# A change to a kernel

A Trainium2 kernel in Tile for eight cores. Each change is traced through the code before it is run; then its result is given, and at the end why.

## The inputs

From the reference program:

~~~python
D_MODEL = 2048
BATCH = 1
SEQ = 256
DEPTH = 2
N_EVEN = (DEPTH + 1) // 2
N_ODD = DEPTH // 2
DN_ALPHA = (2.0 * DEPTH) ** 0.25
DN_BETA = (8.0 * DEPTH) ** -0.25
LN_EPS = 1e-5
CS_BLOCK = 128
POOL_WIDTH = D_MODEL // 2
POOL_WINDOWS = (2, 4, 8, 16)
POOL_GROUPS = len(POOL_WINDOWS)
POOL_GROUP_DIM = POOL_WIDTH // POOL_GROUPS
SB_HEADS = 8
SB_HEAD_DIM = (D_MODEL - POOL_WIDTH) // SB_HEADS
SB_WIDTH = SB_HEADS * SB_HEAD_DIM
SB_BLOCK = 128
EVEN_IN = POOL_WIDTH + 3 * SB_WIDTH
EVEN_MIX = POOL_WIDTH + SB_WIDTH
SGU_WIDTH = D_MODEL
SGU_GROUPS = 8
SGU_GROUP_DIM = SGU_WIDTH // SGU_GROUPS
SGU_CHUNK = 128
ODD_IN = 2 * SGU_WIDTH
FFN_DIM = 5632
N_EXPERTS = 8
TOP_K = 2
EXPERT_DIM = 1408
kernel_name = 'hybrid_pool_stickbreak_sgu_moe_deepnorm'
_first_inputs = setup_float32
_narrow_inputs = setup_float32
~~~

The reference program's inputs, by name, type and shape, before any split over the cores:

~~~text
x: bfloat16 [1, 256, 2048]
even_w_in: bfloat16 [1, 2048, 4096]
even_pool_w: bfloat16 [1, 4, 256, 256]
even_pool_scale: bfloat16 [1, 1024]
even_w_out: bfloat16 [1, 2048, 2048]
even_ln1_g: bfloat16 [1, 2048]
even_ln1_b: bfloat16 [1, 2048]
even_ffn_w_gu: bfloat16 [1, 2048, 11264]
even_ffn_w_down: bfloat16 [1, 5632, 2048]
even_ln2_g: bfloat16 [1, 2048]
even_ln2_b: bfloat16 [1, 2048]
odd_w_in: bfloat16 [1, 2048, 4096]
odd_sgu_ln_g: bfloat16 [1, 2048]
odd_sgu_ln_b: bfloat16 [1, 2048]
odd_sgu_w: bfloat16 [1, 8, 128, 128]
odd_sgu_b: bfloat16 [1, 8, 128]
odd_w_out: bfloat16 [1, 2048, 2048]
odd_ln1_g: bfloat16 [1, 2048]
odd_ln1_b: bfloat16 [1, 2048]
odd_router: bfloat16 [1, 2048, 8]
odd_moe_w_gu: bfloat16 [1, 8, 2048, 2816]
odd_moe_w_down: bfloat16 [1, 8, 1408, 2048]
odd_ln2_g: bfloat16 [1, 2048]
odd_ln2_b: bfloat16 [1, 2048]
~~~

## The kernel

This version passes the check below. Parts that the changes do not touch are left out, as marked.

~~~python
import math
import numpy as np
from concourse import mybir
import concourse.bass as bass
BF = mybir.dt.bfloat16
F32 = mybir.dt.float32
I32 = mybir.dt.int32
ACT = mybir.ActivationFunctionType
ALU = mybir.AluOpType
AX = mybir.AxisListType
G8 = [list(range(8))]
ALPHA = 4.0 ** 0.25
EPS = 1e-5
NEG = -30000.0
A8 = ("core_a", "core_b", "hbm")
def input_shard_spec():
    return {
        "even_pool_w": (None, ("core_a", "core_b"), None, "hbm"),
        "even_pool_scale": (None, A8),
        "odd_sgu_ln_g": (None, A8),
        "odd_sgu_ln_b": (None, A8),
        "odd_sgu_w": (None, A8, None, None),
        "odd_sgu_b": (None, A8, None),
        "odd_moe_w_gu": (None, A8, None, None),
        "odd_moe_w_down": (None, A8, None, None),
    }
def _tables():
# ... lines 28 to 52 left out
    for r in range(8):
        oh[r, :, r] = 1.0
    return band.astype(bf), cf, cb, oh
def kernel(tc, ins, outs):
    nc = tc.nc
    V, S, P, T = nc.vector, nc.scalar, nc.gpsimd, nc.tensor
# ... lines 59 to 63 left out
    pid = nc.sync.partition_id()
    from contextlib import ExitStack
    es = ExitStack()
    cpool = es.enter_context(tc.sbuf_pool(name="const", bufs=1))
    wa = es.enter_context(tc.sbuf_pool(name="wa", bufs=1))
    wb = es.enter_context(tc.sbuf_pool(name="wb", bufs=11))
    ap_ = es.enter_context(tc.sbuf_pool(name="acts", bufs=1))
    pmm = es.enter_context(tc.psum_pool(name="pmm", bufs=2))
    pbig = es.enter_context(tc.psum_pool(name="pbig", bufs=4))
    psm = es.enter_context(tc.psum_pool(name="psm", bufs=2))
    def WA(name, n, off):
        return wa.tile([128, 16, n], BF, name=name, offset=off)
    def WB(name):
        return wb.tile([128, 2048], BF, name=name, tag="wb")
    SYNC, NOSYNC = mybir.DependencyClass.Sync, mybir.DependencyClass.NoSync
    def after(i, j, cls=NOSYNC):
        tc.add_manual_dep(i.ins, j.ins.name, mybir.DependencyInfo(cls, mybir.DependencyReason.DATA), reason="order")
    chain, pend = [], []
    DEPTH = 3
    def wload(us, out, in_, key=None):
        pend.append((us, out, in_, key))
    def emit(ev=None):
        us, out, in_, key = pend.pop(0)
        i = nc.sync.dma_start(out=out() if callable(out) else out, in_=in_)
        if us < .35:
            return 0
        if ev is not None:
            after(i, ev, SYNC)
        if len(chain) >= DEPTH:
            after(i, chain[-DEPTH], SYNC)
        if chain:
            after(i, chain[-1])
        chain.append(i)
        return us
    def loads(us, ev=None):
        while us > 0 and pend:
            us -= emit(ev)
            ev = None
    def need(key):
        while any(p[3] == key for p in pend):
            emit()
    x = ins["x"][0]
    cb = cpool.tile([128, 528], BF, name="cb")
    nc.scalar.dma_start(out=cb[:], in_=cb_d[:, :])
    ident, sel, trile, trilt, ones_b = cb[:, 0:128], cb[:, 128:144], cb[:, 144:272], cb[:, 272:400], cb[:, 400:528]
    xt0 = WB("xt0")
    xt1 = WB("xt1")
    nc.sync.dma_start(out=xt0[:], in_=x[0:128, :])
    nc.sync.dma_start(out=xt1[:], in_=x[128:256, :])
    win = ins["even_w_in"][0].rearrange("(c p) f -> p c f", p=128)
    wqk = []
    for i in range(4):
        t = WB(f"wqk{i}")
        v = t[:].rearrange("p (c f) -> p c f", c=4)
        for s_ in range(3):
            nc.sync.dma_start(out=v[:, :, s_ * 128:(s_ + 1) * 128], in_=win[:, 4 * i:4 * i + 4, bass.ds(pid * 128 + 1024 * (s_ + 1), 128)])
        wqk.append(v)
    cf = cpool.tile([128, 1088], F32, name="cf")
    nc.sync.dma_start(out=cf[:], in_=cf_d[:, :])
# ... lines 123 to 125 left out
    for i in range(2):
        t = WB(f"wp{i}")
        v = t[:].rearrange("p (c f) -> p c f", c=8)
        nc.sync.dma_start(out=v[:], in_=win[:, 8 * i:8 * i + 8, bass.ds((pid >> 1) * 256, 256)])
        wp.append(v)
    band = cpool.tile([128, 2, 256], BF, name="band")
    nc.sync.dma_start(out=band[:], in_=band_d[bass.ds(pid, 1)].rearrange("a p h t -> (a p) h t"))
    poolw = cpool.tile([128, 2, 128], BF, name="poolw")
    nc.sync.dma_start(out=poolw[:], in_=ins["even_pool_w"][0, 0].rearrange("(j p) d -> p j d", p=128))
    vrow = cpool.tile([128, 128], BF, name="vrow")
    prow = cpool.tile([16, 128], BF, name="prow")
# ... lines 137 to 141 left out
    brow = ap_.tile([128, 256], BF, name="brow", tag="brow")
    brz = ap_.tile([128, 512], BF, name="brz", tag="brz")
# ... lines 144 to 157 left out
    FJ = [(g, o, m) for g in range(2) for o, m in ((0, 128), (128, 128), (256, 96))]
    fd = [None] * 6
    lazy = {}
    def lz(key, mk, idx):
        def f():
            if key not in lazy:
                lazy[key] = mk()
            return idx(lazy[key])
        return f
    for j, (g, o, m) in enumerate(FJ):
        wload(1.59, lz(f"fd{j}", lambda j=j: WB(f"fd{j}"), lambda t, m=m: t[0:m, :]), ins["even_ffn_w_down"][0, bass.ds(pid * 704 + g * 352 + o, m), :], "fd")
    oh = cpool.tile([128, 8], F32, name="oh")
    wload(.1, oh[:], oh_d[bass.ds(pid, 1)].rearrange("a p e -> (a p) e"), "sm")
    rw = cpool.tile([128, 16, 8], BF, name="rw")
    wload(.9, rw[:], ins["odd_router"][0].rearrange("(c p) e -> p c e", p=128), "sm")
    sg = cpool.tile([128, 256], BF, name="sg")
    sb_ = cpool.tile([128, 256], BF, name="sb_")
    wload(.2, sg[:], ins["odd_sgu_ln_g"][0:1, :].broadcast_to([128, 256]), "sm")
    wload(.2, sb_[:], ins["odd_sgu_ln_b"][0:1, :].broadcast_to([128, 256]), "sm")
    sbs = cpool.tile([128, 128], BF, name="sbs")
    wload(.2, sbs[:], ins["odd_sgu_b"][0, 0:1, :].broadcast_to([128, 128]), "sm")
    sw = cpool.tile([128, 128], BF, name="sw")
    wload(.2, sw[:], ins["odd_sgu_w"][0, 0], "sm")
    for r in range(8):
        wload(.1, brow[16 * r:16 * r + 16, :], ins["odd_ln1_b"][0:1, r * 256:(r + 1) * 256].broadcast_to([16, 256]), "sm")
        wload(.1, brz[16 * r:16 * r + 16, :], ins["odd_ln2_b"][0:1, r % 4 * 512:(r % 4 + 1) * 512].broadcast_to([16, 512]), "sm")
    osrc = ins["odd_w_in"][0].rearrange("(c p) f -> p c f", p=128)
    for i in range(4):
        for u in range(2):
            wload(.8, lz(f"wodd{i}", lambda i=i: WB(f"wodd{i}"), lambda t, u=u: t[:].rearrange("p (c f) -> p c f", c=4)[:, :, u * 256:(u + 1) * 256]),
                  osrc[:, 4 * i:4 * i + 4, bass.ds(pid * 256 + u * 2048, 256)], "odd")
    for j in range(2):
        wload(1.59, lz(f"wodo{j}", lambda j=j: WB(f"wodo{j}"), lambda t: t[:]), ins["odd_w_out"][0, bass.ds(pid * 256 + j * 128, 128), :], "odd")
    MG = [(0, 256, 45056, 53248), (256, 256, 61440, 69632), (512, 256, 0, 8192), (1024, 384, 77824, 32768), (768, 256, 16384, 24576)]
    msrc = ins["odd_moe_w_gu"][0, 0].rearrange("(c p) f -> p c f", p=128)
    for f0, n, o0, o1 in MG:
        for c in range(0, 16, 4):
            for u in range(2):
                wload(.8 * n / 256, lz(f"mgu{f0}_{u}", lambda f0=f0, n=n, u=u, o=(o0, o1)[u]: WA(f"mgu{f0}_{u}", n, o), lambda t, c=c: t[:, c:c + 4, :]),
                      msrc[:, c:c + 4, u * 1408 + f0:u * 1408 + f0 + n], f"mgu{f0}")
    MJ = [(f0, f0 // 128 + k, k) for f0, n, _, _ in MG for k in range(n // 128)]
    for j in range(11):
        wload(1.59, lz(f"md{j}", lambda j=j: WB(f"md{j}"), lambda t: t[:]), ins["odd_moe_w_down"][0, 0, j * 128:(j + 1) * 128, :], "md")
    loads(6.5)
    flip = [0]
    def evac(out, in_):
        flip[0] ^= 1
        if flip[0]:
            return V.tensor_copy(out=out, in_=in_)
        return S.activation(out, in_, ACT.Copy)
    epst = cpool.tile([128, 1], F32, name="epst")
    V.memset(epst[:], EPS)
    nhalf = cpool.tile([128, 1], F32, name="nhalf")
    V.memset(nhalf[:], -0.5)
    one_c = cpool.tile([128, 1], F32, name="one_c")
    V.memset(one_c[:], 1.0)
    one1 = cpool.tile([1, 1], F32, name="one1")
    V.memset(one1[:], 1.0)
    LNEXP, SILU, GELU = "natural_log_exp_and_others", "silu_and_others", "gelu_apprx_tanh_and_others"
    def preload(name, prev=None, sync=None):
        i = S.preload_act_table_set(name)
        if prev is not None:
            after(i, prev)
        if sync is not None:
            after(i, sync, SYNC)
        return i
    def exchange(h, dst, src, **kw):
        with tc.collective(replica_groups=G8, shared_outs=[dst], sems=1, stream=f"s{h}") as cc:
            cc.remote_dma_broadcast_einops(dst, src, remote_sem=cc.sems[0], **kw)
            cc.wait_inc(cc.sems[0], 16, acquire=[dst])
    def rs(h, part, recv):
        exchange(h, recv, part, rearrange="R (S a) f -> S (R a) f", sizes={"a": 16})
    def ag(h, dst, src):
        exchange(h, dst, src, repeat="R p f -> S p R f")
    def bc_tok(ap):
        return ap.unsqueeze(1).broadcast_to([128, 16, 16])
    def bc_ch(ap):
        return ap.unsqueeze(2).broadcast_to([128, 16, 16])
    def bc2(ap, n):
        return ap.unsqueeze(1).broadcast_to([128, 16, n])
    def stats(xr, sq, nm, n, wide=False):
        st = ap_.tile([128, 4 * n if wide else 2 * n], F32, name=f"st{nm}", tag=f"st{nm[1:]}w" if wide else f"st{nm[1:]}")
        for s_, t in enumerate((xr, sq)):
            if wide:
                o = st[:].rearrange("p (s h b a) -> p s h b a", s=2, b=2, a=16)[:, s_, :, 0, :]
                V.tensor_reduce(out=o, in_=t.rearrange("p c (h a) -> p h a c", a=16), axis=AX.X, op=ALU.add)
            else:
                V.tensor_reduce(out=st[:, s_ * n:(s_ + 1) * n], in_=t.rearrange("p c a -> p a c"), axis=AX.X, op=ALU.add)
        return st
    def colstats(st, xr, nm, n, dep=None, wide=False):
        pst = psm.tile([128, n + 4], F32, name=f"pst{nm}", tag="sm")
        rows = 128 if wide else n
        if wide:
            H = n // 16
            sv = st[:].rearrange("p (s h b a) -> p s h b a", s=2, h=H, b=2)
            V.tensor_copy(out=sv[:, :, :, 1, :], in_=sv[:, :, :, 0, :])
            for q in range(4):
                h = q * H // 4
                T.matmul(pst[32 * q:32 * q + 32, n:n + 2], lhsT=st[:, h * 32:h * 32 + 32], rhs=cboth, start=True, stop=True)
                T.matmul(pst[32 * q:32 * q + 32, n + 2:n + 3], lhsT=st[:, 32 * (H + h):32 * (H + h) + 32], rhs=cneg, start=True, stop=True)
            T.matmul(pst[:, 0:n], lhsT=meanm, rhs=sv[:, 0, :, 0, :], start=True, stop=True)
        else:
            T.matmul(pst[0:n, n:n + 2], lhsT=st[:, 0:n], rhs=cboth, start=True, stop=True)
            T.matmul(pst[0:n, n + 2:n + 3], lhsT=st[:, n:2 * n], rhs=cneg, start=True, stop=True)
            T.matmul(pst[:, 0:n], lhsT=meanm, rhs=st[:, 0:n], start=True, stop=True)
        k = ap_.tile([128, 8], F32, name=f"ks{nm}", tag=f"ks{nm[1:]}")
        V.tensor_copy(out=k[0:rows, 0:3], in_=pst[0:rows, n:n + 3])
        V.scalar_tensor_tensor(out=k[0:rows, 3:4], in0=k[0:rows, 0:1], scalar=k[0:rows, 1:2], in1=epst[0:rows, :], op0=ALU.mult, op1=ALU.add)
        ie = V.tensor_scalar(out=k[0:rows, 4:5], in0=k[0:rows, 2:3], scalar1=k[0:rows, 3:4], scalar2=EPS, op0=ALU.add, op1=ALU.max)
        ip = P.tensor_tensor(out=k[0:rows, 5:6], in0=k[0:rows, 4:5], in1=nhalf[0:rows, :], op=ALU.pow)
        if dep is not None:
            after(ip, dep)
        ix = V.tensor_tensor(out=xr, in0=xr, in1=bc2(pst[:, 0:n], n), op=ALU.subtract)
        after(ix, ie)
        return k, k[0:rows, 5:6], k[0:rows, 4:5]
    class Norm:
        def __init__(self, nm, lk, own_in, own_out):
            self.nm, self.lk, self.own_in, self.own = nm, lk, own_in, own_out
            self.hall = [None, None]
            self.gk, self.bk = vt[:, 32 * lk:32 * lk + 16], vt[:, 32 * lk + 16:32 * lk + 32]
        def front(self, h, recv, wide=False):
            nm = f"{self.nm}{h}"
            xr = ap_.tile([128, 16, 16], F32, name=f"xr{nm}", tag=f"xr{h}")
            sq = ap_.tile([128, 16, 16], F32, name=f"sq{nm}", tag=f"sq{h}")
            px = psm.tile([128, 16, 16], F32, name=f"px{nm}", tag="sm")
            for c in range(16):
                T.matmul(px[:, c, :], lhsT=recv[:, c * 128:(c + 1) * 128], rhs=sel, start=True, stop=True)
            V.scalar_tensor_tensor(out=xr[:], in0=self.own_in[:, h], scalar=ALPHA, in1=px[:], op0=ALU.mult, op1=ALU.add)
            S.activation(sq[:], xr[:], ACT.Square)
            return xr, stats(xr[:], sq[:], nm, 16, wide)
        def replicate(self, h, rc):
            dg = ap_.tile([16, 16], F32, name=f"dg{self.nm}{h}", tag=f"dg{h}")
            V.tensor_scalar(out=dg[:], in0=id32[0:16, 0:16], scalar1=rc, scalar2=None, op0=ALU.mult)
            pr = psm.tile([128, 16], F32, name=f"pr{self.nm}{h}", tag="sm")
            T.matmul(pr[:], lhsT=ones[0:16, :], rhs=dg[:], start=True, stop=True)
            return pr
        def dmajor(self, h, recv, quota, dep=None):
            nm = self.nm
            xr, st = self.front(h, recv)
            yield
            k, rc, ve = colstats(st, xr[:], f"{nm}{h}", 16, dep)
            V.tensor_tensor(out=xr[:], in0=xr[:], in1=bc_ch(self.gk), op=ALU.mult)
            yield
            pr = self.replicate(h, rc)
            V.tensor_tensor(out=xr[:], in0=xr[:], in1=bc_tok(pr[:]), op=ALU.mult)
            obf = ap_.tile([128, 16, 16], BF, name=f"obf{nm}{h}", tag=f"obf{h}")
            iob = V.tensor_tensor(out=obf[:], in0=xr[:], in1=bc_ch(self.bk), op=ALU.add)
            hall = ap_.tile([128, 8, 16, 16], BF, name=f"hall{nm}{h}", tag=f"hall{h}")
            ag(h, hall[:].rearrange("p r c a -> p r (c a)"), obf[:].rearrange("p c a -> p (c a)"))
            loads(quota, iob)
            V.tensor_tensor(out=self.own[:, h], in0=xr[:], in1=bc_ch(self.bk), op=ALU.add)
            self.hall[h] = hall
            yield
        def routed(self, h, recv, quota, dep=None, rdy=None):
            nm = self.nm
            xr, st = self.front(h, recv, True)
            yield
            k, rc, ve = colstats(st, xr[:], f"{nm}{h}", 16, dep, True)
            xb = ap_.tile([128, 4, 2, 2, 16], BF, name=f"xb{nm}{h}", tag=f"obf{h}")
            xrv = xr[:].rearrange("p (q b k) a -> p q b k a", q=4, b=2)
            gkv = self.gk.rearrange("p (q b k) -> p q b k", q=4, b=2)
            for kk in range(2):
                V.tensor_tensor(out=xb[:, :, kk], in0=xrv[:, :, :, kk, :], in1=gkv[:, :, :, kk].unsqueeze(3).broadcast_to([128, 4, 2, 16]), op=ALU.mult)
            yield
            pl = psm.tile([16, 8], F32, name=f"pl{h}", tag="sm")
            for c in range(16):
                T.matmul(pl[:], lhsT=xb[:, c // 4, c % 2, c // 2 % 2, :], rhs=rw[:, c, :], start=c == 0, stop=c == 15)
            pf = pbig.tile([128, 256], F32, name=f"pf{nm}{h}", tag="big")
            for kk in range(2):
                for q in range(4):
                    T.matmul(pf[32 * q:32 * q + 32, kk * 128:(kk + 1) * 128], lhsT=xb[:, q, kk].rearrange("p b a -> p (b a)"), rhs=ident, start=True, stop=True)
            tm = ap_.tile([128, 256], BF, name=f"tm{nm}{h}", tag=f"m{h}")
            lg = ap_.tile([16, 40], F32, name=f"lg{h}")
            V.scalar_tensor_tensor(out=lg[:, 0:8], in0=pl[:], scalar=rc[0:16], in1=bw[:], op0=ALU.mult, op1=ALU.add)
            V.max(out=lg[:, 8:16], in_=lg[:, 0:8])
            V.tensor_scalar(out=lg[:, 16:17], in0=lg[:, 8:9], scalar1=lg[:, 9:10], scalar2=None, op0=ALU.subtract)
            self.tanh = S.activation(lg[:, 17:18], lg[:, 16:17], ACT.Tanh, scale=0.5)
            itm = V.scalar_tensor_tensor(out=tm[:], in0=pf[:], scalar=rc, in1=brow[:], op0=ALU.mult, op1=ALU.add)
            V.tensor_scalar(out=lg[:, 18:19], in0=lg[:, 17:18], scalar1=-0.5, scalar2=0.5, op0=ALU.mult, op1=ALU.add)
            V.tensor_scalar(out=lg[:, 32:40], in0=lg[:, 0:8], scalar1=lg[:, 8:9], scalar2=lg[:, 17:18], op0=ALU.is_equal, op1=ALU.mult)
            V.tensor_scalar(out=lg[:, 24:32], in0=lg[:, 0:8], scalar1=lg[:, 9:10], scalar2=lg[:, 18:19], op0=ALU.is_ge, op1=ALU.mult)
            gt = ap_.tile([16, 8], F32, name=f"gt8{h}")
            V.tensor_tensor(out=gt[:], in0=lg[:, 24:32], in1=lg[:, 32:40], op=ALU.add)
            all_ = ap_.tile([128, 2064], BF, name=f"htm{nm}{h}", tag=f"hall{h}")
            with tc.collective(replica_groups=G8, shared_outs=[all_[:]], sems=1, stream=f"s{h}") as cc:
                if rdy is not None:
                    for sg_ in cc.barrier_signals:
                        tc.add_manual_dep(sg_, rdy.ins.name, mybir.DependencyInfo(NOSYNC, mybir.DependencyReason.DATA), reason="order")
                n = 0
                n += cc.remote_dma_broadcast_einops(all_[:, 0:2048].rearrange("p (r f) -> p r f", r=8), tm[:].rearrange_multi_partition("(r a) f -> r a f", r=8), remote_sem=cc.sems[0], repeat="R r a f -> S (R a) r f")
                n += cc.remote_dma_broadcast_einops(all_[:, 2048:2064].bitcast(F32), gt[:], remote_sem=cc.sems[0], repeat="R a f -> S (R a) f")
                cc.wait_inc(cc.sems[0], n, acquire=[all_[:]])
            self.hall[h] = all_
            if quota:
                loads(quota, itm)
            V.tensor_tensor(out=xr[:], in0=xr[:], in1=bc_ch(self.gk), op=ALU.mult)
            yield
            pr = self.replicate(h, rc[0:16])
            V.tensor_tensor(out=xr[:], in0=xr[:], in1=bc_tok(pr[:]), op=ALU.mult)
            V.tensor_tensor(out=self.own[:, h], in0=xr[:], in1=bc_ch(self.bk), op=ALU.add)
            yield
    preload(LNEXP)
    xT = [ap_.tile([128, 16, 128], BF, name=f"xT{h}", tag=f"hc{h}") for h in range(2)]
    for h, xt in enumerate((xt0, xt1)):
        for b in range(2):
            pt = pbig.tile([128, 8, 128], BF, name=f"pt{h}{b}", tag="big")
# ... lines 364 to 366 left out
    qk = ap_.tile([128, 2, 256], BF, name="qk", tag="u0")
    pqs = [[(psm if j else pmm).tile([128, 128], F32, name=f"pq{j}{h}", tag="sm" if j else "mm") for h in range(2)] for j in range(2)]
    pvs = [pbig.tile([128, 128], F32, name=f"pv{h}", tag="big") for h in range(2)]
# ... lines 370 to 379 left out
    vv = ap_.tile([128, 2, 128], BF, name="vv", tag="x1")
    for h in range(2):
        evac(vv[:, h, :], pvs[h][:])
    zz = psm.tile([128, 384], F32, name="zz", tag="sm")
    T.matmul(zz[:, 0:256], lhsT=qk[:, 1, 0:128], rhs=qk[:, 0, :], start=True, stop=True)
    T.matmul(zz[:, 256:384], lhsT=qk[:, 1, 128:256], rhs=qk[:, 0, 128:256], start=True, stop=True)
    zs = ap_.tile([128, 384], F32, name="zs", tag="g0")
    V.scalar_tensor_tensor(out=zs[:], in0=zz[:], scalar=1.0 / math.sqrt(128.0), in1=amask, op0=ALU.mult, op1=ALU.add)
    sp = ap_.tile([128, 384], F32, name="sp", tag="g1")
    ex = ap_.tile([128, 384], F32, name="ex", tag="oneg")
# ... lines 390 to 392 left out
    V.scalar_tensor_tensor(out=sp[:], in0=zs[:], scalar=0.0, in1=ex[:], op0=ALU.max, op1=ALU.add)
    ss = psm.tile([128, 384], F32, name="ss", tag="sm")
# ... lines 395 to 398 left out
    V.tensor_tensor(out=zs[:], in0=zs[:], in1=ss[:], op=ALU.subtract)
    aa = ap_.tile([128, 384], BF, name="aa", tag="x0")
    ilast = S.activation(aa[:], zs[:], ACT.Exp)
    pp = ap_.tile([128, 2, 256], BF, name="pp", tag="u1")
    for h in range(2):
        ppp = pbig.tile([128, 256], F32, name=f"ppp{h}", tag="big")
# ... lines 405 to 407 left out
    mixT = ap_.tile([128, 2, 256], BF, name="mixT", tag="m1")
    dT = ap_.tile([128, 2, 256], BF, name="dT", tag="m0")
    pd = psm.tile([128, 2, 256], F32, name="pd", tag="sm")
# ... lines 411 to 414 left out
    V.tensor_copy(out=dT[:], in_=pd[:])
    vt = cpool.tile([128, 129], F32, name="vt")
    pvt = psm.tile([128, 130], BF, name="pvt", tag="sm")
    T.transpose(pvt[:, 0:128], vrow[:], ident)
    T.transpose(pvt[:, 128:129], prow[0:1, :], ident[0:1, 0:1])
    V.tensor_copy(out=vt[:], in_=pvt[:, 0:129])
    py = pmm.tile([128, 256], F32, name="py", tag="mm")
    for j in range(2):
        T.matmul(py[:], lhsT=poolw[:, j, :], rhs=dT[:, j, :], start=j == 0, stop=j == 1)
    V.tensor_scalar(out=mixT[:, 0, :], in0=py[:], scalar1=vt[:, 128:129], scalar2=None, op0=ALU.mult)
    pov = pmm.tile([128, 256], F32, name="pov", tag="mm")
# ... lines 426 to 428 left out
    V.tensor_copy(out=mixT[:, 1, :], in_=pov[:])
    vtb = cpool.tile([128, 16, 16], BF, name="vtb")
    P.tensor_copy(out=vtb[:], in_=bc_ch(vt[:, 80:96]))
    own = ap_.tile([128, 2, 16, 16], F32, name="own")
    po = psm.tile([128, 16, 32], BF, name="po", tag="sm")
# ... lines 434 to 436 left out
        V.tensor_copy(out=own[:, h], in_=po[:, :, h * 16:(h + 1) * 16])
    def out_proj(h, lhs_list, rhs_list, nm, quota, hook=None):
        part = ap_.tile([128, 2064], BF, name=f"part{nm}{h}", tag=f"part{h}")
        n = len(lhs_list)
        pb = [pbig.tile([128, 512], F32, name=f"pb{nm}{h}{q}", tag="big") for q in range(4)]
# ... lines 442 to 448 left out
        recv = ap_.tile([128, 2048], BF, name=f"recv{nm}{h}", tag=f"recv{h}")
# ... lines 450 to 453 left out
    ownB = ap_.tile([128, 2, 16, 16], F32, name="ownB")
    na = Norm("a", 0, own, ownB)
    nb = Norm("b", 1, ownB, own)
    nn = Norm("c", 2, own, ownB)
# ... lines 458 to 465 left out
    actT = ap_.tile([128, 11, 256], BF, name="actT", tag="actT")
    def gu(h, j, hook=None):
        g, o, m = FJ[j]
        pg = pmm.tile([128, 2, 128], F32, name=f"pgf{h}{j}", tag="mm")
# ... lines 470 to 474 left out
        sl = ap_.tile([128, 128], F32, name=f"slf{h}{j}", tag=f"u{j % 2}")
        isl = S.activation(sl[0:m, :], pg[0:m, 0, :], ACT.Silu)
        after(isl, pre)
        V.tensor_tensor(out=actT[0:m, j, h * 128:(h + 1) * 128], in0=sl[0:m, :], in1=pg[0:m, 1, :], op=ALU.mult)
        return isl
    def fdown(h):
        need("fd")
        return out_proj(h, [actT[0:FJ[j][2], j, h * 128:(h + 1) * 128] for j in range(6)], [lazy[f"fd{j}"][0:FJ[j][2]] for j in range(6)], "b", (9, 2.4)[h])
    def wou(c):
        return lazy[f"wodd{c // 4}"][:, (c % 4) * 512:(c % 4) * 512 + 512]
    pus, vgs, balls, uTs = {}, {}, {}, {}
    def sgu_copy(h):
        hc = ap_.tile([128, 16, 128], BF, name=f"hc{h}", tag=f"hc{h}")
        for q in range(4):
            o = hc[:, 4 * q:4 * q + 4].rearrange("p c (r a) -> p c r a", a=16)
            i = nb.hall[h][:, :, 4 * q:4 * q + 4].rearrange("p r c a -> p c r a")
            if q == 3:
                S.activation(o, i, ACT.Copy)
            else:
                V.tensor_copy(out=o, in_=i)
        return hc
    def sgu_u(h, j):
        if j == 0:
            pus[h] = pmm.tile([128, 2, 128], F32, name=f"pu{h}", tag="mm")
        for c in range(16):
            T.matmul(pus[h][:, j, :], lhsT=wou(c)[:, j * 128:(j + 1) * 128], rhs=nb.hall[h][:, :, c, :], start=c == 0, stop=c == 15)
        if j == 1:
            uTs[h] = ap_.tile([128, 2, 128], F32, name=f"uT{h}", tag=f"u{h}")
            i = S.activation(uTs[h][:], pus[h][:], ACT.Gelu_apprx_tanh)
            after(i, pre)
            return i
    def sgu_v(h, hc):
        pvv = pmm.tile([128, 256], F32, name=f"pvv{h}", tag="mm")
        for c in range(16):
            T.matmul(pvv[:], lhsT=hc[:, c, :], rhs=wou(c)[:, 256:512], start=c == 0, stop=c == 15)
        vg = ap_.tile([128, 256], F32, name=f"vg{h}", tag=f"g{h}")
        after(S.activation(vg[:], pvv[:], ACT.Gelu_apprx_tanh), pre)
        bst = ap_.tile([128, 6], F32, name=f"bst{h}")
        ibs = V.bn_stats(out=bst[:], in_=vg[:])
        ball = ap_.tile([128, 8, 6], F32, name=f"ball{h}")
        ag(h, ball[:], bst[:])
        loads(2.4, ibs)
        iv = V.tensor_tensor(out=vg[:], in0=vg[:], in1=sg[:], op=ALU.mult)
        vgs[h], balls[h] = vg, ball
        return iv
    mvs = {}
    def sgu_mixa(h):
        ball = balls[h]
        mv = ap_.tile([128, 2], F32, name=f"mv{h}")
        V.bn_aggr(out=mv[:], in_=ball[:].rearrange("p r f -> p (r f)"))
        rst2 = ap_.tile([128, 1], F32, name=f"rst2{h}")
        V.tensor_scalar(out=rst2[:], in0=mv[:, 1:2], scalar1=EPS, scalar2=None, op0=ALU.add)
        ip = P.tensor_tensor(out=rst2[:], in0=rst2[:], in1=nhalf[:], op=ALU.pow)
        mvs[h] = mv, rst2
        return ip
    def sgu_mixb(h):
        vg = vgs[h]
        mv, rst2 = mvs[h]
        V.tensor_scalar(out=mv[:, 1:2], in0=mv[:, 0:1], scalar1=rst2[:], scalar2=-1.0, op0=ALU.mult, op1=ALU.mult)
        cc_ = ap_.tile([128, 256], F32, name=f"cc{h}", tag=f"m{h}")
        V.scalar_tensor_tensor(out=cc_[:], in0=sg[:], scalar=mv[:, 1:2], in1=sb_[:], op0=ALU.mult, op1=ALU.add)
        vln = ap_.tile([128, 256], BF, name=f"vln{h}", tag=f"vln{h}")
        V.scalar_tensor_tensor(out=vln[:], in0=vg[:], scalar=rst2[:], in1=cc_[:], op0=ALU.mult, op1=ALU.add)
        pm = psm.tile([128, 2, 128], F32, name=f"pm{h}", tag="sm")
        for j in range(2):
            T.matmul(pm[:, j, :], lhsT=vln[:, j * 128:(j + 1) * 128], rhs=wT[:], start=True, stop=True)
        return pm
    def sgu_mixc(h, pm):
        uT = uTs[h]
        tmp = ap_.tile([128, 2, 128], F32, name=f"mt{h}", tag=f"m{h}")
        V.tensor_tensor(out=tmp[:], in0=pm[:], in1=sbs[:].unsqueeze(1).broadcast_to([128, 2, 128]), op=ALU.add)
        mx = ap_.tile([128, 2, 128], BF, name=f"mx{h}", tag=f"x{h}")
        V.tensor_tensor(out=mx[:], in0=tmp[:], in1=uT[:], op=ALU.mult)
        return mx
    def sgu_out(h, mx, hook=None):
        return out_proj(h, [mx[:, j, :] for j in range(2)], [lazy["wodo0"], lazy["wodo1"]], "c", 2.4, hook)
# ... lines 551 to 558 left out
    next(lb0)
    gu(1, 3, lambda: next(lb0))
    gu(1, 4)
    need("sm")
    pw = psm.tile([128, 128], BF, name="pw", tag="sm")
    T.transpose(pw[:], sw[:], ident)
    wT = ap_.tile([128, 128], BF, name="wT")
    V.tensor_tensor(out=wT[:], in0=pw[:], in1=trile, op=ALU.mult)
    pbw = psm.tile([16, 8], F32, name="pbw", tag="sm")
    for c in range(16):
        T.matmul(pbw[:], lhsT=vtb[:, c, :], rhs=rw[:, c, :], start=c == 0, stop=c == 15)
    bw = cpool.tile([16, 8], F32, name="bw")
    V.tensor_copy(out=bw[:], in_=pbw[:])
    need("odd")
    hc = sgu_copy(0)
    isl = gu(1, 5)
    r1 = fdown(1)
    sgu_u(0, 0)
    pre = preload(GELU, prev=isl)
    iv = sgu_v(0, hc)
    lb1 = nb.dmajor(1, r1, 3.2, iv)
    next(lb1)
    sgu_u(0, 1)
    next(lb1)
    next(lb1)
    sgu_mixa(0)
    pm = sgu_mixb(0)
# ... lines 586 to 589 left out
    ipw = sgu_mixa(1)
    sgu_u(1, 0)
    sgu_u(1, 1)
    lc0 = nn.routed(0, r0, 3.2, iv, ipw)
    pm = sgu_mixb(1)
    next(lc0)
    mx = sgu_mixc(1, pm)
    r1 = sgu_out(1, mx, lambda: next(lc0))
    next(lc0)
    pre = preload(SILU, prev=nn.tanh)
    lc1 = nn.routed(1, r1, 3.2)
    gates = []
    oneg = ap_.tile([128, 2, 256], BF, name="oneg", tag="oneg")
    ohT = ap_.tile([128, 2, 2, 128], BF, name="ohT", tag="ohT")
    actF = actT
    actT = ap_.tile([128, 11, 256], BF, name="actT2", tag="actT")
    sls = [ap_.tile([128, 128], F32, name=f"slm{j}", tag=f"u{j}") for j in range(2)]
    pgm = [pmm.tile([128, 2, 128], F32, name=f"pgm{j}", tag="mm") for j in range(2)]
    for j in range(2):
        V.memset(pgm[j][:], 0.0)
        V.memset(sls[j][:], 0.0)
    cnt0 = ap_.tile([128, 1], F32, name="cntz")
    R = {}
    def route(h):
        htm = nn.hall[h]
        jk = ap_.tile([128, 8], F32, name=f"jk{h}")
        gt = ap_.tile([128, 1], F32, name=f"gt{h}")
        V.tensor_tensor(out=jk[:], in0=htm[:, 2048:2064].bitcast(F32), in1=oh[:], op=ALU.mult)
        V.tensor_reduce(out=gt[:], in_=jk[:], axis=AX.X, op=ALU.add)
        mkb = ap_.tile([128, 1], BF, name=f"mkb{h}")
        mk = ap_.tile([128, 1], F32, name=f"mk{h}")
        V.tensor_scalar(out=mkb[:], in0=gt[:], scalar1=0.0, scalar2=None, op0=ALU.is_gt)
        V.tensor_scalar(out=mk[:], in0=gt[:], scalar1=0.0, scalar2=None, op0=ALU.is_gt)
        pp_ = psm.tile([128, 2], F32, name=f"ppos{h}", tag="sm")
        T.matmul(pp_[:, 0:1], lhsT=trilt, rhs=mkb[:], start=True, stop=True)
        T.matmul(pp_[:, 1:2], lhsT=ones_b, rhs=mkb[:], start=True, stop=True)
        pos = ap_.tile([128, 2], F32, name=f"pos{h}")
        V.tensor_copy(out=pos[:], in_=pp_[:])
        cnt = ap_.tile([1, 4], I32, name=f"cnt{h}")
        V.tensor_scalar(out=cnt[:, 0:1], in0=pos[0:1, 1:2], scalar1=1.0, scalar2=None, op0=ALU.max)
        onel = ap_.tile([128, 128], BF, name=f"onel{h}", tag=f"x{h}")
        V.tensor_scalar(out=onel[:], in0=iota[:, 0:128], scalar1=pos[:, 0:1], scalar2=mk[:], op0=ALU.is_equal, op1=ALU.mult)
        if h == 0:
            V.tensor_copy(out=cnt[:, 1:2], in_=pos[0:1, 1:2])
            V.tensor_copy(out=cnt0[:], in_=pos[:, 1:2])
            R["off"] = V.value_load(cnt[0:1, 1:2], min_val=0, max_val=128)
        else:
            c2 = ap_.tile([1, 1], F32, name="c2")
            V.tensor_tensor(out=c2[:], in0=pos[0:1, 1:2], in1=cnt0[0:1, :], op=ALU.add)
            V.tensor_scalar(out=c2[:], in0=c2[:], scalar1=128.5, scalar2=511.0, op0=ALU.is_ge, op1=ALU.mult)
            V.tensor_scalar(out=cnt[:, 1:2], in0=c2[:], scalar1=1.0, scalar2=None, op0=ALU.add)
        R[h] = (htm, gt, mk, pos, cnt, onel)
        gates.append(gt)
    def gather(h):
        htm, gt, mk, pos, cnt, onel = R[h]
        hg = ap_.tile([128, 16, 128], BF, name=f"hg{h}", tag=f"hc{h}")
        for q in range(4):
            pgt = pbig.tile([128, 4, 128], F32, name=f"pgt{h}{q}", tag="big")
            for k in range(4):
                c = q * 4 + k
                T.matmul(pgt[:, k, :], lhsT=htm[:, c * 128:(c + 1) * 128], rhs=onel[:], start=True, stop=True)
            evac(hg[:, q * 4:q * 4 + 4, :], pgt[:])
        regs = {}
        for nm, eng in (("T", T), ("S", S)):
            n = eng.value_load(cnt[0:1, 0:1], min_val=1, max_val=128)
            r0 = eng.shape_register(h)
            eng.move_shape([r0], [[(1, n)]])
            regs[nm] = r0
        R["hg", h], R["regs", h] = hg, regs
    def onehots(h):
        htm, gt, mk, pos, cnt, onel = R[h]
        if h == 0:
            V.tensor_scalar(out=oneg[:, 0, :], in0=iota, scalar1=pos[:, 0:1], scalar2=mk[:], op0=ALU.is_equal, op1=ALU.mult)
        else:
            V.tensor_tensor(out=pos[:, 0:1], in0=pos[:, 0:1], in1=cnt0[:], op=ALU.add)
            V.tensor_scalar(out=oneg[:, 1, :], in0=iota, scalar1=pos[:, 0:1], scalar2=mk[:], op0=ALU.is_equal, op1=ALU.mult)
            bregs = {}
            for nm, eng in (("T", T), ("S", S), ("V", V)):
                n = eng.value_load(cnt[0:1, 1:2], min_val=1, max_val=512)
                r0 = eng.shape_register(2)
                eng.move_shape([r0], [[(1, n)]])
                bregs[nm] = r0
            R["bregs"] = bregs
        pot = psm.tile([128, 2, 128], BF, name=f"pot{h}", tag="sm")
        for b in range(2):
            T.transpose(pot[:, b, :], oneg[:, h, b * 128:(b + 1) * 128], ident)
        V.tensor_copy(out=ohT[:, :, h, :], in_=pot[:])
    def mgu_block(h, t):
        f0, j, kk = MJ[t]
        need(f"mgu{f0}")
        pg, hg, regs = pgm[t % 2], R["hg", h], R["regs", h]
        for u in range(2):
            for c in range(16):
                T.matmul(pg[:, u, :].shape_from_register(regs["T"]), lhsT=lazy[f"mgu{f0}_{u}"][:, c, kk * 128:(kk + 1) * 128],
                         rhs=hg[:, c, :].shape_from_register(regs["T"]), start=c == 0, stop=c == 15)
        sl = sls[t % 2]
        isl = S.activation(sl[:].shape_from_register(regs["S"]), pg[:, 0, :].shape_from_register(regs["S"]), ACT.Silu)
        after(isl, pre)
        o = actT[:, j, 0:128] if h == 0 else actT[:, j, bass.ds(R["off"], 128)]
        V.tensor_tensor(out=o, in0=sl[:], in1=pg[:, 1, :], op=ALU.mult)
    next(lc1)
    next(lc1)
    route(0)
    gather(0)
    next(lc1)
    mgu_block(0, 0)
    mgu_block(0, 1)
    mgu_block(0, 2)
    mgu_block(0, 3)
    mgu_block(0, 4)
    route(1)
    mgu_block(0, 5)
    next(lc0)
    gather(1)
    mgu_block(0, 6)
    onehots(0)
    mgu_block(0, 7)
    next(lc1)
    mgu_block(0, 8)
    mgu_block(0, 9)
    mgu_block(0, 10)
    V.memset(actT[:, :, 128:256], 0.0)
    mgu_block(1, 0)
    onehots(1)
    loads(99)
    bregs = R["bregs"]
    for t in range(1, 11):
        mgu_block(1, t)
        if t == 3:
            y1 = ap_.tile([128, 2048], BF, name="y1", tag="hall1")
            V.memset(y1[:], 0.0)
    y0 = ap_.tile([128, 2048], BF, name="y0", tag="hall0")
    rB, sB, vB = bregs["T"], bregs["S"], bregs["V"]
    parts = [ap_.tile([128, 2064], BF, name=f"partd{h}", tag=f"part{h}") for h in range(2)]
    recvs = [ap_.tile([128, 2048], BF, name=f"recvd{h}", tag=f"recv{h}") for h in range(2)]
    need("md")
    md = [lazy[f"md{j}"] for j in range(11)]
    def down(q):
        cs = slice(q * 512, (q + 1) * 512)
        pd0 = pbig.tile([128, 512], F32, name=f"pd0{q}", tag="big")
        for i in range(11):
            T.matmul(pd0[:], lhsT=actT[:, i, 0:128], rhs=md[i][:, cs], start=i == 0, stop=i == 10)
        evac(y0[:, cs], pd0[:])
        pd1 = pbig.tile([128, 512], F32, name=f"pd1{q}", tag="big")
        for i in range(11):
            T.matmul(pd1[:].shape_from_register(rB), lhsT=actT[:, i, 128:256], rhs=md[i][:, cs].shape_from_register(rB), start=i == 0, stop=i == 10)
        if q % 2:
            V.tensor_copy(out=y1[:, cs].shape_from_register(vB), in_=pd1[:].shape_from_register(vB))
        else:
            S.activation(y1[:, cs].shape_from_register(sB), pd1[:].shape_from_register(sB), ACT.Copy)
    def scatter(q):
        cs = slice(q * 512, (q + 1) * 512)
        for h in range(2):
            pb = (pmm if h else psm).tile([128, 512], F32, name=f"pbs{h}{q}", tag="mm" if h else "sm")
            T.matmul(pb[:], lhsT=ohT[:, 0, h, :], rhs=y0[:, cs], start=True, stop=False)
            T.matmul(pb[:].shape_from_register(rB), lhsT=ohT[:, 1, h, :], rhs=y1[:, cs].shape_from_register(rB), start=False, stop=True)
            if h:
                V.tensor_scalar(out=parts[h][:, cs], in0=pb[:], scalar1=gates[h][:], scalar2=None, op0=ALU.mult)
            else:
                S.activation(parts[h][:, cs], pb[:], ACT.Copy, scale=gates[h][:])
        if q % 2:
            ds = slice((q - 1) * 512, (q + 1) * 512)
            for h in range(2):
                rs(h, parts[h][:, ds], recvs[h][:, ds])
# ... lines 754 to 759 left out
    xr = ap_.tile([128, 16, 32], F32, name="xrz", tag="hc0")
    sq = ap_.tile([128, 16, 32], F32, name="sqz", tag="hc1")
    for d in range(2):
        sl = slice(d * 8, (d + 1) * 8)
        px = psm.tile([128, 8, 2, 16], F32, name=f"pxz{d}", tag="sm")
        for h in range(2):
            for c in range(8):
                T.matmul(px[:, c, h, :], lhsT=recvs[h][:, (d * 8 + c) * 128:(d * 8 + c + 1) * 128], rhs=sel, start=True, stop=True)
            V.scalar_tensor_tensor(out=xr[:, sl, h * 16:(h + 1) * 16], in0=ownB[:, h, sl], scalar=ALPHA, in1=px[:, :, h, :], op0=ALU.mult, op1=ALU.add)
        S.activation(sq[:, sl], xr[:, sl], ACT.Square)
    st = stats(xr[:], sq[:], "zz", 32, True)
    k, rc, ve = colstats(st, xr[:], "zz", 32, None, True)
    xb = ap_.tile([128, 2, 2, 4, 2, 16], BF, name="xbz", tag="actT")
    for h in range(2):
        for qq in range(2):
            V.tensor_tensor(out=xb[:, h, qq].rearrange("p k b a -> p b k a"), in0=xr[:, qq * 8:qq * 8 + 8, h * 16:(h + 1) * 16].rearrange("p (b k) a -> p b k a", b=2),
                            in1=gk[:, qq * 8:qq * 8 + 8].rearrange("p (b k) -> p b k", b=2).unsqueeze(3).broadcast_to([128, 2, 4, 16]), op=ALU.mult)
    tm = ap_.tile([128, 512], BF, name="tmz", tag="m0")
    pf = pbig.tile([128, 512], F32, name="pfz", tag="big")
    for c in range(4):
        for q in range(4):
            T.matmul(pf[32 * q:32 * q + 32, c * 128:(c + 1) * 128], lhsT=xb[:, q // 2, q % 2, c].rearrange("p b a -> p (b a)"), rhs=ident, start=True, stop=True)
    V.scalar_tensor_tensor(out=tm[:], in0=pf[:], scalar=rc, in1=brz[:], op0=ALU.mult, op1=ALU.add)
    for h in range(2):
        og = ap_.tile([128, 2048], BF, name=f"og{h}", tag=f"hall{h}")
        with tc.collective(replica_groups=G8, shared_outs=[og[:]], sems=1, stream=f"s{h}") as cc:
            n = 0
            n += cc.remote_dma_broadcast_einops(og[:].rearrange("p (q f) -> p q f", q=4), tm[64 * h:64 * h + 64, :].rearrange_multi_partition("(q a) f -> q a f", q=4), remote_sem=cc.sems[0], repeat="R q a f -> S (R a) q f")
            cc.wait_inc(cc.sems[0], n, acquire=[og[:]])
        (nc.scalar if h else nc.sync).dma_start(out=outs[0][0, h * 128:(h + 1) * 128, :], in_=og[:])
    es.close()
~~~

## The check

Each version is built for the chip and then run in the instruction-level simulator with its race detector on. The run must end, and the outputs must be finite and agree with the reference within bounds. A version can fail by a data race, a semaphore race, a deadlock, NaN or inf, wrong values, a read of memory that it has not written, or a refusal by the build. The simulator fills memory that was never written with NaN and refuses most reads of bytes that still belong to an earlier tile. Tile gives a tile its slot at its first write; tiles of one tag take their slots in the order in which the code first writes them, while other ready work may be reordered; a deadlock over slots is found when the kernel is built.

## Change 1, to the kernel above

~~~diff
--- before.py
+++ after.py
@@ -79,7 +79,8 @@
     def after(i, j, cls=NOSYNC):
         tc.add_manual_dep(i.ins, j.ins.name, mybir.DependencyInfo(cls, mybir.DependencyReason.DATA), reason="order")
     chain, pend = [], []
-    DEPTH = 3
+    DEPTH = 2.35
+    hold = {"md"}
     def wload(us, out, in_, key=None):
         pend.append((us, out, in_, key))
     def emit(ev=None):
@@ -89,14 +90,18 @@
             return 0
         if ev is not None:
             after(i, ev, SYNC)
-        if len(chain) >= DEPTH:
-            after(i, chain[-DEPTH], SYNC)
+        acc = 0.0
+        for p, u in reversed(chain):
+            acc += u
+            if acc >= DEPTH:
+                after(i, p, SYNC)
+                break
         if chain:
-            after(i, chain[-1])
-        chain.append(i)
+            after(i, chain[-1][0])
+        chain.append((i, us))
         return us
     def loads(us, ev=None):
-        while us > 0 and pend:
+        while us > 0 and pend and pend[0][3] not in hold:
             us -= emit(ev)
             ev = None
     def need(key):
@@ -196,8 +201,10 @@
                 wload(.8 * n / 256, lz(f"mgu{f0}_{u}", lambda f0=f0, n=n, u=u, o=(o0, o1)[u]: WA(f"mgu{f0}_{u}", n, o), lambda t, c=c: t[:, c:c + 4, :]),
                       msrc[:, c:c + 4, u * 1408 + f0:u * 1408 + f0 + n], f"mgu{f0}")
     MJ = [(f0, f0 // 128 + k, k) for f0, n, _, _ in MG for k in range(n // 128)]
-    for j in range(11):
-        wload(1.59, lz(f"md{j}", lambda j=j: WB(f"md{j}"), lambda t: t[:]), ins["odd_moe_w_down"][0, 0, j * 128:(j + 1) * 128, :], "md")
+    for q in range(2):
+        for j in range(11):
+            cs_ = slice(q * 1024, (q + 1) * 1024)
+            wload(.8, lz(f"md{j}", lambda j=j: WB(f"md{j}"), lambda t, cs_=cs_: t[:, cs_]), ins["odd_moe_w_down"][0, 0, j * 128:(j + 1) * 128, cs_], "md")
     loads(6.5)
     flip = [0]
     def evac(out, in_):
@@ -260,6 +267,7 @@
             T.matmul(pst[0:n, n:n + 2], lhsT=st[:, 0:n], rhs=cboth, start=True, stop=True)
             T.matmul(pst[0:n, n + 2:n + 3], lhsT=st[:, n:2 * n], rhs=cneg, start=True, stop=True)
             T.matmul(pst[:, 0:n], lhsT=meanm, rhs=st[:, 0:n], start=True, stop=True)
+        yield
         k = ap_.tile([128, 8], F32, name=f"ks{nm}", tag=f"ks{nm[1:]}")
         V.tensor_copy(out=k[0:rows, 0:3], in_=pst[0:rows, n:n + 3])
         V.scalar_tensor_tensor(out=k[0:rows, 3:4], in0=k[0:rows, 0:1], scalar=k[0:rows, 1:2], in1=epst[0:rows, :], op0=ALU.mult, op1=ALU.add)
@@ -270,6 +278,12 @@
         ix = V.tensor_tensor(out=xr, in0=xr, in1=bc2(pst[:, 0:n], n), op=ALU.subtract)
         after(ix, ie)
         return k, k[0:rows, 5:6], k[0:rows, 4:5]
+    def run(gen):
+        while True:
+            try:
+                next(gen)
+            except StopIteration as e:
+                return e.value
     class Norm:
         def __init__(self, nm, lk, own_in, own_out):
             self.nm, self.lk, self.own_in, self.own = nm, lk, own_in, own_out
@@ -286,8 +300,12 @@
             S.activation(sq[:], xr[:], ACT.Square)
             return xr, stats(xr[:], sq[:], nm, 16, wide)
         def replicate(self, h, rc):
+            return self.repl2(h, self.repl1(h, rc))
+        def repl1(self, h, rc):
             dg = ap_.tile([16, 16], F32, name=f"dg{self.nm}{h}", tag=f"dg{h}")
             V.tensor_scalar(out=dg[:], in0=id32[0:16, 0:16], scalar1=rc, scalar2=None, op0=ALU.mult)
+            return dg
+        def repl2(self, h, dg):
             pr = psm.tile([128, 16], F32, name=f"pr{self.nm}{h}", tag="sm")
             T.matmul(pr[:], lhsT=ones[0:16, :], rhs=dg[:], start=True, stop=True)
             return pr
@@ -295,7 +313,7 @@
             nm = self.nm
             xr, st = self.front(h, recv)
             yield
-            k, rc, ve = colstats(st, xr[:], f"{nm}{h}", 16, dep)
+            k, rc, ve = run(colstats(st, xr[:], f"{nm}{h}", 16, dep))
             V.tensor_tensor(out=xr[:], in0=xr[:], in1=bc_ch(self.gk), op=ALU.mult)
             yield
             pr = self.replicate(h, rc)
@@ -312,7 +330,7 @@
             nm = self.nm
             xr, st = self.front(h, recv, True)
             yield
-            k, rc, ve = colstats(st, xr[:], f"{nm}{h}", 16, dep, True)
+            k, rc, ve = yield from colstats(st, xr[:], f"{nm}{h}", 16, dep, True)
             xb = ap_.tile([128, 4, 2, 2, 16], BF, name=f"xb{nm}{h}", tag=f"obf{h}")
             xrv = xr[:].rearrange("p (q b k) a -> p q b k a", q=4, b=2)
             gkv = self.gk.rearrange("p (q b k) -> p q b k", q=4, b=2)
@@ -322,7 +340,7 @@
             pl = psm.tile([16, 8], F32, name=f"pl{h}", tag="sm")
             for c in range(16):
                 T.matmul(pl[:], lhsT=xb[:, c // 4, c % 2, c // 2 % 2, :], rhs=rw[:, c, :], start=c == 0, stop=c == 15)
-            pf = pbig.tile([128, 256], F32, name=f"pf{nm}{h}", tag="big")
+            pf = psm.tile([128, 256], F32, name=f"pf{nm}{h}", tag="sm")
             for kk in range(2):
                 for q in range(4):
                     T.matmul(pf[32 * q:32 * q + 32, kk * 128:(kk + 1) * 128], lhsT=xb[:, q, kk].rearrange("p b a -> p (b a)"), rhs=ident, start=True, stop=True)
@@ -346,13 +364,18 @@
                 n = 0
                 n += cc.remote_dma_broadcast_einops(all_[:, 0:2048].rearrange("p (r f) -> p r f", r=8), tm[:].rearrange_multi_partition("(r a) f -> r a f", r=8), remote_sem=cc.sems[0], repeat="R r a f -> S (R a) r f")
                 n += cc.remote_dma_broadcast_einops(all_[:, 2048:2064].bitcast(F32), gt[:], remote_sem=cc.sems[0], repeat="R a f -> S (R a) f")
+                self.sent = cc.last_trigger
                 cc.wait_inc(cc.sems[0], n, acquire=[all_[:]])
             self.hall[h] = all_
+            if h:
+                hold.clear()
             if quota:
                 loads(quota, itm)
             V.tensor_tensor(out=xr[:], in0=xr[:], in1=bc_ch(self.gk), op=ALU.mult)
             yield
-            pr = self.replicate(h, rc[0:16])
+            dg = self.repl1(h, rc[0:16])
+            yield
+            pr = self.repl2(h, dg)
             V.tensor_tensor(out=xr[:], in0=xr[:], in1=bc_tok(pr[:]), op=ALU.mult)
             V.tensor_tensor(out=self.own[:, h], in0=xr[:], in1=bc_ch(self.bk), op=ALU.add)
             yield
@@ -513,7 +536,7 @@
         ibs = V.bn_stats(out=bst[:], in_=vg[:])
         ball = ap_.tile([128, 8, 6], F32, name=f"ball{h}")
         ag(h, ball[:], bst[:])
-        loads(2.4, ibs)
+        loads((2.4, .8)[h], ibs)
         iv = V.tensor_tensor(out=vg[:], in0=vg[:], in1=sg[:], op=ALU.mult)
         vgs[h], balls[h] = vg, ball
         return iv
@@ -590,24 +613,25 @@
     ipw = sgu_mixa(1)
     sgu_u(1, 0)
     sgu_u(1, 1)
+    pgm = [pmm.tile([128, 2, 128], F32, name=f"pgm{j}", tag="mm") for j in range(2)]
+    sls = [ap_.tile([128, 128], F32, name=f"slm{j}") for j in range(2)]
+    for j in range(2):
+        V.memset(pgm[j][:], 0.0)
+        P.memset(sls[j][:], 0.0)
     lc0 = nn.routed(0, r0, 3.2, iv, ipw)
     pm = sgu_mixb(1)
     next(lc0)
+    next(lc0)
     mx = sgu_mixc(1, pm)
+    next(lc0)
     r1 = sgu_out(1, mx, lambda: next(lc0))
-    next(lc0)
     pre = preload(SILU, prev=nn.tanh)
-    lc1 = nn.routed(1, r1, 3.2)
+    lc1 = nn.routed(1, r1, 99)
     gates = []
     oneg = ap_.tile([128, 2, 256], BF, name="oneg", tag="oneg")
     ohT = ap_.tile([128, 2, 2, 128], BF, name="ohT", tag="ohT")
     actF = actT
     actT = ap_.tile([128, 11, 256], BF, name="actT2", tag="actT")
-    sls = [ap_.tile([128, 128], F32, name=f"slm{j}", tag=f"u{j}") for j in range(2)]
-    pgm = [pmm.tile([128, 2, 128], F32, name=f"pgm{j}", tag="mm") for j in range(2)]
-    for j in range(2):
-        V.memset(pgm[j][:], 0.0)
-        V.memset(sls[j][:], 0.0)
     cnt0 = ap_.tile([128, 1], F32, name="cntz")
     R = {}
     def route(h):
@@ -670,6 +694,7 @@
                 eng.move_shape([r0], [[(1, n)]])
                 bregs[nm] = r0
             R["bregs"] = bregs
+    def onehotsT(h):
         pot = psm.tile([128, 2, 128], BF, name=f"pot{h}", tag="sm")
         for b in range(2):
             T.transpose(pot[:, b, :], oneg[:, h, b * 128:(b + 1) * 128], ident)
@@ -687,37 +712,39 @@
         after(isl, pre)
         o = actT[:, j, 0:128] if h == 0 else actT[:, j, bass.ds(R["off"], 128)]
         V.tensor_tensor(out=o, in0=sl[:], in1=pg[:, 1, :], op=ALU.mult)
+    im = P.memset(actT[:, :, 128:256], 0.0)
+    after(im, nn.sent)
+    next(lc1)
+    route(0)
     next(lc1)
     next(lc1)
-    route(0)
     gather(0)
     next(lc1)
-    mgu_block(0, 0)
-    mgu_block(0, 1)
-    mgu_block(0, 2)
-    mgu_block(0, 3)
-    mgu_block(0, 4)
+    for t in range(6):
+        mgu_block(0, t)
     route(1)
-    mgu_block(0, 5)
+    mgu_block(0, 6)
+    mgu_block(0, 7)
+    gather(1)
+    for t in range(8, 11):
+        mgu_block(0, t)
+    mgu_block(1, 0)
+    onehots(0)
+    onehots(1)
+    bregs = R["bregs"]
+    mgu_block(1, 1)
     next(lc0)
-    gather(1)
-    mgu_block(0, 6)
-    onehots(0)
-    mgu_block(0, 7)
     next(lc1)
-    mgu_block(0, 8)
-    mgu_block(0, 9)
-    mgu_block(0, 10)
-    V.memset(actT[:, :, 128:256], 0.0)
-    mgu_block(1, 0)
-    onehots(1)
-    loads(99)
-    bregs = R["bregs"]
-    for t in range(1, 11):
+    mgu_block(1, 2)
+    onehotsT(0)
+    next(lc0)
+    mgu_block(1, 3)
+    onehotsT(1)
+    next(lc1)
+    y1 = ap_.tile([128, 2048], BF, name="y1", tag="hall1")
+    im = P.memset(y1[:], 0.0)
+    for t in range(4, 11):
         mgu_block(1, t)
-        if t == 3:
-            y1 = ap_.tile([128, 2048], BF, name="y1", tag="hall1")
-            V.memset(y1[:], 0.0)
     y0 = ap_.tile([128, 2048], BF, name="y0", tag="hall0")
     rB, sB, vB = bregs["T"], bregs["S"], bregs["V"]
     parts = [ap_.tile([128, 2064], BF, name=f"partd{h}", tag=f"part{h}") for h in range(2)]
@@ -768,7 +795,7 @@
             V.scalar_tensor_tensor(out=xr[:, sl, h * 16:(h + 1) * 16], in0=ownB[:, h, sl], scalar=ALPHA, in1=px[:, :, h, :], op0=ALU.mult, op1=ALU.add)
         S.activation(sq[:, sl], xr[:, sl], ACT.Square)
     st = stats(xr[:], sq[:], "zz", 32, True)
-    k, rc, ve = colstats(st, xr[:], "zz", 32, None, True)
+    k, rc, ve = run(colstats(st, xr[:], "zz", 32, None, True))
     xb = ap_.tile([128, 2, 2, 4, 2, 16], BF, name="xbz", tag="actT")
     for h in range(2):
         for qq in range(2):
~~~

### Trace

1. The hunks in order.
 - `DEPTH = 2.35`, `hold = {"md"}`. `emit` walks `chain` of `(i, us)`. `loads` stops at held keys.
 - `md` loads become 22 half-tiles, in `wb`.
 - `colstats` is a generator, `run` drains one, and `replicate` splits in two.
 - `pf` goes from `pbig` "big" to `psm` "sm". `self.sent = cc.last_trigger`; `hold.clear()` when h is 1.
 - The `sgu_v` quota for h=1 is .8.
 - `pgm` and `sls` are made earlier; `sls` leaves tags u0/u1, and its memset goes to Pool. The lc1 quota is 99.
 - `onehotsT` is split off. The routing and expert order is rewritten; the memsets of `actT` and `y1` go to Pool.
 - The last `colstats` is wrapped in `run`.

2. Load chain. With entries of 1.59, the walk gives 1.59, then 3.18 >= 2.35, so the wait is on the second back; with .8 entries it gives .8, 1.6, 2.4, so the third. With too short a chain, no wait is added. Every edge points to an earlier DMA on the same queue, so no cycle arises. `after(i, p, SYNC)` and `chain[-1][0]` both take the instruction, not the pair.

3. `md` halves. `cs_=cs_` and `j=j` are bound as defaults. First trip: q=0, j=0 makes `md0` and fills columns 0:1024. Middle: q=1, j=0 finds `lazy["md0"]` and fills 1024:2048. Last: q=1, j=10. `down` reads 512-column slices of all 11 tiles after `need("md")`, so every byte read is written. Eleven tiles need all 11 `wb` slots. `hold` is cleared in lc1's fourth stage, and by then the readers of fd, wodd and wodo (`fdown(1)`, `sgu_u(1,1)`, `sgu_out(1)`) are already in the code. No `md` slot waits for a reader that follows its load.

4. Does quota 99 leave anything behind? At most about 35.2 for mgu plus 17.6 for md remains, under 99. The five MG ranges are disjoint: 0 to 32768, 32768 to 45056, 45056 to 77824, 77824 to 90112. The first load waits on `itm`, which needs only lc1's input and printed constants loaded earlier, so nothing queued behind it feeds it.

5. Generator counts. `routed` yields after front, after the pst matmuls, after xb, after the collective, after `repl1`, at the end: six. lc0 gets next, next, next, the hook in `sgu_out`, then two among the h=1 blocks: six. The out_proj body is partly left out, but the old lc0 had four yields and printed calls that leave room for exactly one hook call. lc1 gets one before `route(0)`, two after it, one after `gather(0)`, two later: six. `dmajor` and the "zz" call drain through `run`, and `StopIteration.value` carries the triple.

6. Names before use. `nn.sent` and `nn.tanh` are set in lc0's fourth stage, which runs in the hook, before `preload(SILU...)` and before `after(im, nn.sent)`. `hall[0]` is set there too, before `route(0)`; `hall[1]` in lc1's fourth, before `route(1)`. `R["bregs"]` is filled in `onehots(1)` before it is read. Whether `cc.last_trigger` offers `.ins` is builder behaviour that the lines do not show.

7. Do the "sm" slots (two) lock up? Sequence: pm1, px0, pst0. pm1 is read by `sgu_mixc(1, pm)`, which follows pst0, but px0 is freed by its scalar_tensor_tensor, so pst0 takes that slot. Then pl and pf: pm1 is freed by mixc, pst0 by `ix`, both earlier in the code. lc1: px1, ppos0, pst1, pl1, pf1, ppos1; each predecessor's reader precedes the next pair. Late: pot0, pr0, pot1, pr1, each with its reader at once. Closed.

8. "mm" slots. `pgm[0]` and `pgm[1]` now take both after pvv1 and pu1, whose Gelu readers come earlier in the code. The next printed "mm" user is `scatter`, after all blocks. out_proj prints `pb` from `pbig`; its matmul lines are left out. `V.memset` to fp32 PSUM is legal. The banks keep their zeros until the blocks, so columns past n are finite.

9. `sls` on Pool: SBUF fp32, legal. Without a tag, would both share one slot? `gt{h}` is also untagged, and both copies live until `scatter` in a one-buffer pool; that could not build if the variable name ruled, so the name separates them. Growth is 1024 bytes.

10. Space. wa 90112 and wb 45056 give 135168. The printed acts tiles: hc 8192, hall 8256, part 8256, recv 8192, own pair 4096, xr and sq 4096, obf 1024, actT 5632, oneg 1536, ohT 1024, g 3072, u 2048, m 2048, x 1280, brow and brz 1536, making 60288, plus about 4.2 KB of small ones. Const comes to about 10.5 KB. The sum is near 210144, and 211168 after the change. The Trainium skill's SBUF page leaves about 208 KiB, 212992 bytes. It fits by about 1.8 KB if the omitted lines allocate nothing further; that is the narrow point.

11. `actT2` memset first. It takes the slot once `fdown(1)`'s matmuls release the old tile. It covers columns 128:256. `mgu_block(0,j)` writes 0:128; `mgu_block(1,j)` writes off to off+128, with off at most 128, so inside 256, and still follows both writes. The run-time range of `mgu_block(1,j)` can overlap the memset's columns, so Tile orders the Pool memset before those VectorE writes.

12. `y1` in hall1 is first written after `route(1)` and `gather(1)`, the readers of `htm1`. Its Pool memset waits for PE work whose input was sent by an earlier trigger; no circle across cores. `route(0)` moved ahead of lc1's `colstats` waits only on gather 0, sent earlier by every core.

13. One-hots. `onehots(1)` adds `cnt0` into pos after `onel` was made in `route(1)`. `oneg` halves are written before `onehotsT` reads them. mgu_block(1,0) uses only `R["off"]` and regs from `gather(1)`, which now precedes it. Order holds.

14. Weighing: every suspicion traced closes. The riskiest new access is the early Pool memset of `actT`, closed by tile tracking and by block 0 preceding block 1 for each j. What remains open is the 1 KB of growth and `last_trigger`. The forecast is a pass.

Verdict before the run: it passes the check (chance of passing: 77 in 100).

### Result

The version passed the check.

## Why change 1 passed

A near version deadlocked:

~~~text
concourse.bass_interp.DeadlockException: Deadlock detected!
Tile pfc0_1596 (needed by I-1597, InstMatmult from kernel.py::346) is waiting for a slot of tag 'big' of pool 'pbig' (bufs=4); all of that tag's slots are held by pbc10_1571, pbc11_1572, pbc12_1573, pbc13_1574.
If the tiles on a line above must be live at the same time, raise bufs= for their tag or give some of them another tag.
Core 0, ins I-1598, InstMatmult from kernel.py::346 deadlocked waiting for instruction I-1597, InstMatmult from kernel.py::346 to start in instruction I-1598
[cut]
~~~

From that version to this one:

~~~diff
--- before.py
+++ after.py
@@ -341,5 +341,5 @@
             for c in range(16):
                 T.matmul(pl[:], lhsT=xb[:, c // 4, c % 2, c // 2 % 2, :], rhs=rw[:, c, :], start=c == 0, stop=c == 15)
-            pf = pbig.tile([128, 256], F32, name=f"pf{nm}{h}", tag="big")
+            pf = psm.tile([128, 256], F32, name=f"pf{nm}{h}", tag="sm")
             for kk in range(2):
                 for q in range(4):
~~~

The easiest place to break was PSUM slots inside `out_proj`. `colstats` gained a `yield`, `routed` uses `yield from`, and `lc0` is advanced three times before `sgu_out(1, mx, lambda: next(lc0))`. The hook therefore runs the fourth stage, which writes `pl` and `pf`. In the kernel before the change the hook ran the second stage, and `pf` came from the `next(lc0)` after `sgu_out`.

`out_proj` takes four tiles, `pb{nm}{h}{q}`, from `pbig`, tag "big", which has `bufs=4`. With `pf` in the same tag, the near version stopped: `pfc0` wanted a slot while `pbc10` to `pbc13` held all four. Likely those slots could be released only by work behind `pf` on the in-order PE stream; the `out_proj` lines that would show it are left out.

The line that holds is `pf = psm.tile([128, 256], F32, name=f"pf{nm}{h}", tag="sm")`, the only difference between the two versions. Two "sm" slots suffice. `pm1` is read in `sgu_mixc(1, pm)` and `pst0` in the `xr` subtraction, both before the hook, so `pl` and `pf` take those slots. The printed `out_proj` lines take no "sm" tile.

The rule, a tile waits until its tag has a free slot, is in the message. The build found that deadlock, so it gave no program.

The trace in hindsight. The forecast was right. Step 7 decided it: its "sm" order recounts correctly, and the six stages of step 5 agree. It reached only half the cause. No step asked why `pf` left "big" or compared the hook's new stage with the four `pb` slots, though step 8 noted `pb` from `pbig`. False step: 13, "uses only `R["off"]` and regs": `mgu_block` also reads `R["hg", h]`, which `gather(1)` fills too. Step 2's "Every edge points to an earlier DMA" holds only for the chain edges: `after(i, ev, SYNC)` points to a compute instruction such as `itm`. Resting on left-out lines or a guess: steps 5 and 8 on `out_proj`, step 8 also on the unprinted `sgu_v(1)` call, step 10 on omitted allocations and rounded sums, step 6 on `cc.last_trigger`. The pass settles that the space fits and that `last_trigger` works in this build. It settles nothing about the chip.

To carry over. When an added `yield` shifts which generator stage runs in a hook, list the tiles that the stage first writes and count their tag's slots against those that the function around the hook holds at that point.
